# A change to a kernel

A Trainium2 kernel in Tile. Each change is traced through the code before it is run; then its result is given, and at the end why.

## The inputs

From the reference program:

~~~python
D_MODEL = 2048
BATCH = 1
SEQ = 512
DEPTH = 1
D_MIX = D_MODEL
GDN_DK = 128
GDN_DV = 128
GDN_HEADS = (D_MIX // 2) // GDN_DV
GDN_CHUNK = 64
CONV_K = 5
HGRN_DK = 128
HGRN_DV = 128
HGRN_HEADS = (D_MIX - GDN_HEADS * GDN_DV) // HGRN_DV
HGRN_CHUNK = 32
D_FF = -(-8 * D_MODEL // (3 * 256)) * 256
NORM_EPS = 1e-6
GA_QK = GDN_HEADS * GDN_DK
GA_V = GDN_HEADS * GDN_DV
GDN_CONV_CH = 2 * GA_QK + GA_V
HB_K = HGRN_HEADS * HGRN_DK
HB_V = HGRN_HEADS * HGRN_DV
SPLIT_SIZES = (GDN_CONV_CH, GA_V, 2 * GDN_HEADS, 2 * GDN_HEADS, HB_K, 2 * HB_K, HB_V, HB_V)
D_IN = GDN_CONV_CH + GA_V + 4 * GDN_HEADS + 3 * HB_K + 2 * HB_V
kernel_name = "hybrid_gdn_hgrn2_parallel_bidir_block"
_drawn_inputs = setup_inputs
def setup_inputs(seed: int = 0) -> dict:
    key = jax.random.key(seed)
    ks = jax.random.split(key, 16)
    f32 = jnp.float32
    nrm = lambda k, shape, fan_in: jax.random.normal(k, shape, f32) * fan_in ** -0.5
    gain = lambda k, shape: 1.0 + 0.02 * jax.random.normal(k, shape, f32)
    dt = jnp.exp(jax.random.uniform(ks[5], (DEPTH, 2, GDN_HEADS), f32,
                                    np.log(1e-3).astype(np.float32), np.log(0.1).astype(np.float32)))
    return {
        "x": jax.random.normal(ks[0], (BATCH, SEQ, D_MODEL), f32),
        "norm1_w": gain(ks[1], (DEPTH, D_MODEL)),
        "w_in": nrm(ks[2], (DEPTH, D_MODEL, D_IN), D_MODEL),
        "conv_w": nrm(ks[3], (DEPTH, CONV_K, GDN_CONV_CH), CONV_K),
        "gdn_a_log": jnp.log(jax.random.uniform(ks[4], (DEPTH, 2, GDN_HEADS), f32, 1.0, 16.0)),
        "gdn_dt_bias": dt + jnp.log(-jnp.expm1(-dt)),
        "gdn_norm_w": gain(ks[6], (DEPTH, GDN_DV)),
        "hgrn_lb_logits": 0.1 * jax.random.normal(ks[7], (DEPTH + 1, 2, HB_K), f32),
        "hgrn_norm_w": gain(ks[8], (DEPTH, HGRN_DV)),
        "w_out": nrm(ks[9], (DEPTH, D_MIX, D_MODEL), D_MIX),
        "norm2_w": gain(ks[10], (DEPTH, D_MODEL)),
        "w_gate": nrm(ks[11], (DEPTH, D_MODEL, D_FF), D_MODEL),
        "w_up": nrm(ks[12], (DEPTH, D_MODEL, D_FF), D_MODEL),
        "w_down": nrm(ks[13], (DEPTH, D_FF, D_MODEL), D_FF),
        "norm_f_w": gain(ks[14], (D_MODEL,)),
    }
def setup_inputs(seed=0):
    import zlib
    import numpy as np
    out = dict(_drawn_inputs(seed))
    spreads = {}
    factors = {'norm1_w': 3.558,
     'gdn_norm_w': 6.728,
     'hgrn_lb_logits': 21.883,
     'hgrn_norm_w': 58.236,
     'norm2_w': 11.806,
     'norm_f_w': 7.734}
    for name, (base, spread) in spreads.items():
        noise = np.random.default_rng([zlib.crc32(name.encode()), seed]).standard_normal(out[name].shape)
        drawn = base * np.exp(spread * noise) if base else spread * noise
        out[name] = __import__('jax').numpy.asarray(drawn.astype(out[name].dtype))
    for name, factor in factors.items():
        out[name] = (out[name] * factor).astype(out[name].dtype)
    return out
~~~

## The kernel

This version passes the check below. Parts that the changes do not touch are left out, as marked.

~~~python
from contextlib import ExitStack
import numpy as np
import concourse.bass as bass
import concourse.tile as tile
from concourse import mybir
from concourse.masks import make_identity
F32 = mybir.dt.float32
F32R = mybir.dt.float32r
U8 = mybir.dt.uint8
AF = mybir.ActivationFunctionType
ALU = mybir.AluOpType
PSUM = bass.MemoryType.PSUM
DRAM = bass.MemoryType.DRAM
P = 128
T = 512
NT = T // P
D = 2048
KT = D // P
DFF = 5632
H = 8
# ... lines 21 to 25 left out
def shape_constants():
# ... lines 27 to 31 left out
    tri = np.stack([tri_f, tri_b], axis=1)
    sgn = np.concatenate([-np.ones(16), np.ones(16)]).astype(np.float32)[:, None]
    return np.ascontiguousarray(lev), np.ascontiguousarray(tri), sgn
class Block:
    def __init__(self, ctx, tc, a, out):
        self.ctx, self.tc, self.nc, self.a, self.out = ctx, tc, tc.nc, a, out
        self.const = ctx.enter_context(tc.tile_pool(name="const", bufs=1))
        self.dram = ctx.enter_context(tc.tile_pool(name="dram", bufs=1, space=DRAM))
        self.wts = ctx.enter_context(tc.tile_pool(name="wts", bufs=3))
        self.acts = ctx.enter_context(tc.tile_pool(name="acts", bufs=1))
# ... lines 42 to 72 stand in the diff
        nc.vector.memset(self.ones, 1.0)
        self.ones_r = const.tile([P, P], F32R, name="ones_r")
        nc.vector.tensor_copy(out=self.ones_r, in_=self.ones)
        self.eps = const.tile([P, 1], F32, name="eps")
        nc.vector.memset(self.eps, EPS)
        self.qbias = const.tile([P, 1], F32, name="qbias")
        nc.vector.memset(self.qbias, float(np.log(P ** -0.5)))
# ... lines 80 to 85 stand in the diff
        nc.scalar.dma_start(out=lev, in_=a["c_lev"])
        nc.gpsimd.tensor_copy(out=self.lev, in_=lev)
        r1 = tmp.tile([120, P], F32, name="r1")
        nc.scalar.dma_start(out=r1, in_=a["conv_w"][0].rearrange("k (c p) -> (k c) p", p=P))
        r2 = tmp.tile([50, P], F32, name="r2")
        nc.scalar.dma_start(out=r2[0:32], in_=a["hgrn_lb_logits"].rearrange("l d (h p) -> (l d h) p", p=P))
        nc.scalar.dma_start(out=r2[32:48], in_=a["norm2_w"][0].rearrange("(k p) -> k p", p=P))
        nc.scalar.dma_start(out=r2[48:49], in_=a["gdn_norm_w"])
        nc.scalar.dma_start(out=r2[49:50], in_=a["hgrn_norm_w"])
        pt = ps.tile([P, T], F32, name="sc")
        nc.tensor.transpose(out=pt[:, 0:120], in_=r1, identity=self.ident[0:120, 0:120])
        nc.tensor.transpose(out=pt[:, 128:178], in_=r2, identity=self.ident[0:50, 0:50])
        self.convw = const.tile([P, 5, 24], F32, name="convw")
        nc.vector.tensor_copy(out=self.convw.rearrange("p k c -> p (k c)"), in_=pt[:, 0:120])
        self.cols = const.tile([P, 50], F32, name="cols")
        nc.vector.tensor_copy(out=self.cols, in_=pt[:, 128:178])
# ... lines 102 to 107 left out
        nc.vector.tensor_tensor(out=e[:, 0], in0=l0, in1=m, op=ALU.subtract)
        nc.vector.tensor_tensor(out=e[:, 1], in0=l1, in1=m, op=ALU.subtract)
        nc.scalar.activation(out=e, in_=e, func=AF.Exp)
        nc.vector.tensor_tensor(out=m, in0=e[:, 0], in1=e[:, 1], op=ALU.add)
        nc.vector.reciprocal(out=m, in_=m)
        self.lb = const.tile([P, 2, 16], F32, name="lb")
        nc.vector.tensor_tensor(out=self.lb[:, 0], in0=e[:, 0], in1=m, op=ALU.mult)
        nc.vector.tensor_scalar(out=self.lb[:, 1], in0=self.lb[:, 0], scalar1=-1.0, scalar2=1.0, op0=ALU.mult, op1=ALU.add)
    def norm1(self, ps, tmp):
# ... lines 117 to 119 left out
        xv = a["x"][0].rearrange("(t p) d -> t p d", p=P)
        for t in range(NT):
            xt = tmp.tile([P, D], F32, name="x0", bufs=2)
            nc.sync.dma_start(out=xt, in_=xv[t])
# ... lines 124 to 126 left out
            nc.scalar.activation(out=ss[:, 1:2], in_=ss[:, 0:1], func=AF.Ln, scale=1.0 / D, bias=self.eps)
            nc.scalar.activation(out=ss[:, 1:2], in_=ss[:, 1:2], func=AF.Exp, scale=-0.5)
            nc.vector.scalar_tensor_tensor(out=xt, in0=xt, scalar=ss[:, 1:2], in1=w1, op0=ALU.mult, op1=ALU.mult)
            for kq in range(4):
                pt = ps.tile([P, T], F32, name="sc")
                for j in range(4):
                    k = kq * 4 + j
                    nc.tensor.transpose(out=pt[:, j * P:(j + 1) * P], in_=xt[:, k * P:(k + 1) * P], identity=self.ident)
                h = self.hh[:, kq * 4:(kq + 1) * 4, t * P:(t + 1) * P]
                l = self.hl[:, kq * 4:(kq + 1) * 4, t * P:(t + 1) * P]
                pv = pt.rearrange("p (j c) -> p j c", c=P)
                nc.scalar.copy(out=h, in_=pv)
                nc.vector.tensor_tensor(out=l, in0=pv, in1=h.bitcast(F32), op=ALU.subtract)
    def gates_a(self, big, ps, tmp):
        nc, a, const = self.nc, self.a, self.const
# ... lines 142 to 150 left out
        nc.vector.tensor_scalar(out=nega, in0=nega, scalar1=-1.0, scalar2=None, op0=ALU.mult)
        pb = big.tile([P, T], F32, name="big")
        self.project(pb[0:32, :], a["w_in"][0], OFF_BA, self.ah, self.al, n=32)
        v = tmp.tile([32, T], F32, name="ba_v")
        nc.vector.tensor_scalar(out=v, in0=pb[0:32, :], scalar1=sgn, scalar2=dtb, op0=ALU.mult, op1=ALU.add)
        l = tmp.tile([32, T], F32, name="ba_l")
        nc.scalar.activation(out=l, in_=v, func=AF.Abs)
        nc.scalar.activation(out=l, in_=l, func=AF.Exp, scale=-1.0)
        nc.scalar.activation(out=l, in_=l, func=AF.Ln, bias=1.0)
        nc.vector.scalar_tensor_tensor(out=l, in0=v, scalar=0.0, in1=l, op0=ALU.max, op1=ALU.add)
        beta = tmp.tile([16, T], F32, name="ba_b")
        nc.scalar.activation(out=beta, in_=l[0:16], func=AF.Exp, scale=-1.0)
        self.d_beta = self.dram.tile([16, T], F32, name="d_beta")
        nc.sync.dma_start(out=self.d_beta, in_=beta)
        nc.vector.tensor_scalar(out=l, in0=l, scalar1=nega, scalar2=None, op0=ALU.mult)
        pt = ps.tile([P, T], F32, name="sc")
        for c in range(NT):
            nc.tensor.transpose(out=pt[:, c * 32:(c + 1) * 32], in_=l[:, c * P:(c + 1) * P], identity=self.ident[0:32, 0:32])
        g = tmp.tile([P, NT, 32], F32, name="ba_g")
        nc.vector.tensor_copy(out=g.rearrange("p c r -> p (c r)"), in_=pt[:, 0:128])
        pg = ps.tile([P, T], F32, name="sc").rearrange("p (x c r) -> p x c r", x=8, c=NT)
        for c in range(NT):
            for d in range(2):
                nc.tensor.matmul(pg[:, 0, c, d * 8:(d + 1) * 8], lhsT=self.tri[:, d, :], rhs=g[:, c, 16 + d * 8:24 + d * 8],
                                 start=True, stop=True)
            nc.tensor.matmul(pg[:, 1, c, :], lhsT=self.ones, rhs=g[:, c, 16:32], start=True, stop=True)
        self.gcol = const.tile([P, NT, 16], F32, name="gcol")
        self.ngam = const.tile([P, NT, 16], F32, name="ngam")
        self.kdc = const.tile([P, NT, 16], F32, name="kdc")
        self.glast = const.tile([P, NT, 16], F32, name="glast")
        nc.vector.tensor_copy(out=self.gcol, in_=pg[:, 0])
        nc.scalar.activation(out=self.glast, in_=pg[:, 1], func=AF.Exp)
        nc.vector.tensor_tensor(out=self.kdc, in0=pg[:, 1], in1=self.gcol, op=ALU.subtract)
        nc.scalar.activation(out=self.kdc, in_=self.kdc, func=AF.Exp)
        nc.scalar.activation(out=self.ngam, in_=self.gcol, func=AF.Exp)
        nc.vector.tensor_scalar(out=self.ngam, in0=self.ngam, scalar1=-1.0, scalar2=None, op0=ALU.mult)
        pr = ps.tile([P, T], F32, name="sc")
        for c in range(NT):
            nc.tensor.transpose(out=pr[0:16, c * P:(c + 1) * P], in_=self.gcol[:, c, :], identity=self.ident)
        rows = tmp.tile([16, 2, T], F32, name="ba_r")
        nc.vector.tensor_copy(out=rows[:, 0], in_=pr[0:16, :])
# ... lines 192 to 216 stand in the diff
        else:
            nc.scalar.activation(out=rs, in_=rs, func=AF.Exp, scale=-0.5, bias=bias)
        return rs
    def proj_tile(self, col):
        pb = self.psb.tile([P, T], F32, name="big")
        self.project(pb, self.a["w_in"][0], col, self.ah, self.al)
        return pb
    def conv_silu(self, col, out):
        nc = self.nc
        ct = col // P
# ... lines 227 to 258 stand in the diff
        heads = (h0, h0 + 1)
        q, k, vt = {}, {}, {}
        for name, off, dst, bias in (("k", OFF_K, k, None), ("q", OFF_Q, q, self.qbias)):
# ... lines 262 to 273 stand in the diff
            for c in range(NT):
                cs = slice(c * P, (c + 1) * P)
                nc.tensor.matmul(gram[:, cs], lhsT=k[h][:, cs], rhs=k[h][:, cs], start=True, stop=True)
                nc.tensor.matmul(qk[:, cs], lhsT=k[h][:, cs], rhs=q[h][:, cs], start=True, stop=True)
            for d in range(2):
                r = d * 8 + h
                gb = sc.tile([P, NT, P], F32, name="gb", bufs=3)
                nc.sync.dma_start(out=gb.rearrange("p c t -> p (c t)"), in_=self.d_rows[r, 0].partition_broadcast(P))
                nc.gpsimd.tensor_tensor(out=gb, in0=gb, in1=self.gcol[:, :, r:r + 1].broadcast_to([P, NT, P]), op=ALU.subtract)
# ... lines 283 to 293 stand in the diff
                    nc.sync.dma_start(out=d_l[lane + b:lane + 16:4].rearrange("c r j -> r c j"), in_=lt[bs, :, bs])
        ln = sc.tile([64, 32, 32], F32, name="ln", bufs=1)
        nc.sync.dma_start(out=ln.rearrange("p r j -> p (r j)"), in_=d_l.rearrange("p r j -> p (r j)"))
        bl = sc.tile([64, 32], F32, name="bl", bufs=1)
        for hi_, h in enumerate(heads):
            for d in range(2):
                nc.sync.dma_start(out=bl[hi_ * 32 + d * 16:hi_ * 32 + d * 16 + 16],
                                  in_=self.d_beta[d * 8 + h].rearrange("(x i) -> x i", i=32))
        nc.vector.tensor_tensor(out=ln, in0=ln, in1=bl.unsqueeze(2).broadcast_to([64, 32, 32]), op=ALU.mult)
        s = sc.tile([64, 32, 32], F32, name="ls", bufs=1)
        tmp = sc.tile([64, 256], F32, name="lt", bufs=1)
        nc.gpsimd.memset(s, 0.0)
        nc.gpsimd.memset(bass.AP(tensor=s.tensor, offset=s.offset, ap=[list(s.ap[0]), [33, 32]]), 1.0)
        for j in range(31):
            n, m = 31 - j, j + 1
            tv = tmp[:, :n * m].rearrange("p (r j) -> p r j", j=m)
            nc.vector.tensor_tensor(out=tv, in0=ln[:, j + 1:, j:j + 1].broadcast_to([64, n, m]),
                                    in1=s[:, j:j + 1, 0:m].broadcast_to([64, n, m]), op=ALU.mult)
            nc.vector.tensor_tensor(out=s[:, j + 1:, 0:m], in0=s[:, j + 1:, 0:m], in1=tv, op=ALU.subtract)
        bb = bl.unsqueeze(1).broadcast_to([64, 32, 32])
        nc.vector.tensor_tensor(out=s, in0=s, in1=bb, op=ALU.mult)
        nc.scalar.copy(out=ln.rearrange("p r j -> p j r"), in_=s)
# ... lines 316 to 328 stand in the diff
        q64 = sc.tile([P, NT, 64], F32, name="q64", bufs=1)
        nc.gpsimd.memset(q64, 0.0)
        for d in range(2):
            lane = hi_ * 32 + d * 16
            pm = sc.tile([P, NT, P], F32, name=f"P{d}", bufs=1)
            nc.gpsimd.memset(pm, 0.0)
            main, other = (d_s[1 - d], d_s[d])
            for b in range(4):
                bs = slice(b * 32, (b + 1) * 32)
                nc.sync.dma_start(out=pm[bs, :, bs], in_=main[lane + b:lane + 16:4].rearrange("c r j -> r c j"))
            nc.sync.dma_start(out=dia[:, d], in_=other[lane:lane + 16].rearrange("(c b) r j -> (b r) c j", b=4))
            for b in (0, 1) if d == 0 else (2, 3):
                bs = slice(b * 32, (b + 1) * 32)
                nc.sync.dma_start(out=q64[bs, :, (b % 2) * 32:(b % 2) * 32 + 32],
                                  in_=other[lane + b:lane + 16:4].rearrange("c r j -> r c j"))
            Pm.append(pm)
        pf, pb = Pm
        Lf, Lb = L[h, 0], L[h, 1]
        y_ps = pss.tile([P, T], F32, name="sc")[:, :128].rearrange("p (c j) -> p c j", c=NT)
        for c in range(NT):
            for lo in (0, 64):
                l, u = slice(lo, lo + 32), slice(lo + 32, lo + 64)
                nc.tensor.matmul(y_ps[l, c], lhsT=Lf[u, c, l], rhs=pf[u, c, u], start=True, stop=True, tile_position=(lo + 32, lo))
                nc.tensor.matmul(y_ps[u, c], lhsT=Lb[l, c, u], rhs=pb[l, c, l], start=True, stop=True, tile_position=(lo, lo + 32))
        y = sc.tile([P, NT, 64], F32, name="y64", bufs=1)[:, :, 0:32]
        nc.vector.tensor_copy(out=y, in_=y_ps)
        z_ps = pss.tile([P, T], F32, name="sc")[:, :128].rearrange("p (c j) -> p c j", c=NT)
        for c in range(NT):
            for lo in (0, 64):
                l, u = slice(lo, lo + 32), slice(lo + 32, lo + 64)
                nc.tensor.matmul(z_ps[l, c], lhsT=dia[l, 0, c], rhs=y[l, c], start=True, stop=True, tile_position=(lo, lo))
                nc.tensor.matmul(z_ps[u, c], lhsT=dia[u, 1, c], rhs=y[u, c], start=True, stop=True, tile_position=(lo + 32, lo + 32))
        for lo in (0, 64):
            l, u = slice(lo, lo + 32), slice(lo + 32, lo + 64)
            nc.scalar.mul(out=pf[l, :, u], in_=z_ps[l], mul=-1.0)
            nc.scalar.mul(out=pb[u, :, l], in_=z_ps[u], mul=-1.0)
        for c in range(NT):
            nc.vector.transpose(out=q64[32:64, c, 0:32], in_=pf[0:32, c, 32:64])
            nc.vector.transpose(out=q64[64:96, c, 32:64], in_=pb[96:128, c, 64:96])
        l, u = slice(0, 64), slice(64, 128)
        y_ps = pss.tile([P, T], F32, name="sc")[:, :256].rearrange("p (c j) -> p c j", c=NT)
        for c in range(NT):
            nc.tensor.matmul(y_ps[l, c], lhsT=Lf[u, c, l], rhs=pf[u, c, u], start=True, stop=True, tile_position=(64, 0))
            nc.tensor.matmul(y_ps[u, c], lhsT=Lb[l, c, u], rhs=pb[l, c, l], start=True, stop=True, tile_position=(0, 64))
        y6 = sc.tile([P, NT, 64], F32, name="y64", bufs=1)
        nc.vector.tensor_copy(out=y6, in_=y_ps)
        z_ps = pss.tile([P, T], F32, name="sc")[:, :256].rearrange("p (c j) -> p c j", c=NT)
        for c in range(NT):
            nc.tensor.matmul(z_ps[l, c], lhsT=q64[l, c], rhs=y6[l, c], start=True, stop=True, tile_position=(0, 0))
            nc.tensor.matmul(z_ps[u, c], lhsT=q64[u, c], rhs=y6[u, c], start=True, stop=True, tile_position=(64, 64))
# ... lines 379 to 385 stand in the diff
            nc.sync.dma_start(out=g, in_=self.d_rows[d * 8 + h, 1].partition_broadcast(P))
            gbc.append(g)
        o_ps = self.pso.tile([P, T], F32, name="oT")
        S = [None, None]
        first = True
        for step in range(NT):
            for d in range(2):
                r = d * 8 + h
                c = step if d == 0 else NT - 1 - step
                cs = slice(c * P, (c + 1) * P)
                col = lambda t: t[:, c, r:r + 1]
                if step:
                    qd = sc.tile([P, P], F32, name="qd", bufs=2)
                    nc.gpsimd.tensor_tensor(out=qd, in0=q[:, cs], in1=gbc[d][:, cs], op=ALU.mult)
                    ks = pss.tile([P, T], F32, name="sc")[:, :P]
                    nc.tensor.matmul(ks, lhsT=k[:, cs], rhs=S[d], start=True, stop=True)
                    rr = sc.tile([P, P], F32, name="rr", bufs=2)
                    nc.vector.scalar_tensor_tensor(out=rr, in0=ks, scalar=col(self.ngam), in1=vt[:, c], op0=ALU.mult, op1=ALU.add)
                else:
                    rr = vt[:, c]
                w_ps = pss.tile([P, T], F32, name="sc")[:, :P]
                nc.tensor.matmul(w_ps, lhsT=Pm[d][:, c], rhs=rr, start=True, stop=True)
                w = sc.tile([P, P], F32, name="w", bufs=3)
                if step < NT - 1:
                    wk = sc.tile([P, P], F32, name="wk", bufs=2)
                    nc.vector.tensor_scalar(out=wk, in0=w_ps, scalar1=col(self.kdc), scalar2=None, op0=ALU.mult)
                nc.scalar.copy(out=w, in_=w_ps)
                if step < NT - 1:
                    s_ps = pss.tile([P, T], F32, name="sc")[:, :P]
                    nc.tensor.matmul(s_ps, lhsT=kt[:, c], rhs=wk, start=True, stop=True)
                    sn = sc.tile([P, P], F32, name="S", bufs=4)
                    if step:
                        nc.vector.scalar_tensor_tensor(out=sn, in0=S[d], scalar=col(self.glast), in1=s_ps, op0=ALU.mult, op1=ALU.add)
                    else:
                        nc.vector.tensor_copy(out=sn, in_=s_ps)
                last = step == NT - 1 and d == 1
# ... lines 422 to 450 stand in the diff
        nc.gpsimd.tensor_tensor(out=X[:, 1], in0=q, in1=f[:, 1], op=ALU.mult)
        nc.gpsimd.tensor_tensor(out=X[:, 2], in0=q, in1=f[:, 0], op=ALU.mult)
        kc = sc.tile([P, T], F32, name="kc", bufs=2)
        nc.gpsimd.tensor_tensor(out=kc, in0=X[:, 0], in1=X[:, 3], op=ALU.add)
        AT = sc.tile([P, NT, P], F32, name="AT", bufs=1)
        dp = pss.tile([P, T], F32, name="sc")
        for c in range(NT):
            cs = slice(c * P, (c + 1) * P)
            nc.tensor.matmul(dp[:, cs], lhsT=kc[:, cs], rhs=q[:, cs], start=True, stop=True)
        nc.scalar.copy(out=AT.rearrange("p c t -> p (c t)"), in_=dp)
        def halves(base, arr, jump, hs, c0, n):
            return bass.AP(tensor=base.tensor, offset=base.offset + arr * T + c0,
                           ap=[list(base.ap[0]), [2 * hs, n], [jump * T + hs, 2], [1, hs]])
        tot = f
        for li, hs in enumerate(LEVELS):
            kc = sc.tile([P, T], F32, name="kc", bufs=2)
            nc.scalar.copy(out=kc.rearrange("p (n a h) -> p n a h", a=2, h=hs), in_=halves(X, 0, 3, hs, 0, T // (2 * hs)))
            lp = pss.tile([P, T], F32, name="sc")
            for c in range(NT):
                cs = slice(c * P, (c + 1) * P)
                nc.tensor.matmul(lp[:, cs], lhsT=kc[:, cs], rhs=halves(X, 1, 1, hs, c * P, P // (2 * hs)), start=True, stop=True)
            nc.vector.copy_predicated(out=AT, mask=self.lev[:, li:li + 1, :].broadcast_to([P, NT, P]),
                                      data=lp.rearrange("p (c t) -> p c t", c=NT))
# ... lines 474 to 486 stand in the diff
        kft = []
        for d, arr in ((0, 0), (1, 3)):
            pt = pss.tile([P, T], F32, name="sc")
            rng = range(0, 3) if d == 0 else range(1, 4)
            for c in rng:
                nc.tensor.transpose(out=pt[:, c * P:(c + 1) * P], in_=X[:, arr, c * P:(c + 1) * P], identity=self.ident)
            kt = sc.tile([P, NT, P], F32, name="kc", bufs=2)
            nc.scalar.copy(out=kt[:, rng[0]:rng[-1] + 1].rearrange("p c d -> p (c d)"), in_=pt[:, rng[0] * P:(rng[-1] + 1) * P])
            kft.append(kt)
        first = True
        for step in range(NT):
            for d in range(2):
                c = step if d == 0 else NT - 1 - step
                cs = slice(c * P, (c + 1) * P)
                if d == 0:
                    nc.tensor.matmul(o_ps[:, cs], lhsT=vt[:, c], rhs=AT[:, c], start=first, stop=False, skip_group_check=True)
                    first = False
                last = step == NT - 1 and d == 1
                if step:
                    nc.tensor.matmul(o_ps[:, cs], lhsT=S[d], rhs=X[:, 2 if d == 0 else 1, cs], start=False, stop=last, skip_group_check=True)
# ... lines 507 to 513 stand in the diff
                        nc.vector.tensor_copy(out=sn, in_=s_ps)
                    S[d] = sn
        self.finish(o_ps, self.whb, H + h)
    def mixers(self):
        tc = self.tc
        self.d_y = self.dram.tile([2 * H, P, T], F32, name="d_y")
        self.d_g = self.dram.tile([2 * H, P, T], F32, name="d_g")
        self.hh = self.acts.tile([P, KT, T], F32R, name="hi")
        self.hl = self.acts.tile([P, KT, T], F32R, name="lo")
        self.ah = [self.hh[:, k] for k in range(KT)]
# ... lines 524 to 531 stand in the diff
                self.gates_a(self.psb, self.pss, tmp)
            self.sc = st.enter_context(tc.tile_pool(name="sc", bufs=1))
            pend = []
            for g in range(4):
                self.gdn_pair(2 * g)
                for p in pend:
                    self.gate(*p)
                for i in range(2):
# ... lines 540 to 544 left out
    def out_proj(self, psb, late, xb):
        nc, tc, a = self.nc, self.tc, self.a
        yh = self.acts.tile([P, KT, T], F32R, name="hi")
        yl = self.acts.tile([P, KT, T], F32R, name="lo")
        for k in range(KT):
            yt = late.tile([P, T], F32, name="yt", bufs=2)
            nc.scalar.dma_start(out=yt, in_=self.d_y[k])
            gt = late.tile([P, T], F32, name="gt", bufs=2)
            nc.scalar.dma_start(out=gt, in_=self.d_g[k])
            nc.gpsimd.tensor_tensor(out=yt, in0=yt, in1=gt, op=ALU.mult)
            self.split_act(yt, yh[:, k], yl[:, k])
        xv = a["x"][0].rearrange("(t p) d -> t p d", p=P)
        self.x1 = [xb.tile([P, D], F32, name=f"x1_{t}") for t in range(NT)]
        for t in range(NT):
            nc.scalar.dma_start(out=self.x1[t], in_=xv[t])
        self.gh = xb.tile([P, KT, T], F32R, name="x1h")
        self.gl = xb.tile([P, KT, T], F32R, name="x1l")
        ss = xb.tile([P, NT, 4], F32, name="ss2")
        wv = a["w_out"][0].rearrange("(kt p) n -> p kt n", p=P)
        for dc in range(4):
# ... lines 565 to 578 stand in the diff
                nc.scalar.activation(out=junk, in_=self.x1[t][:, ds_], func=AF.Square, accum_out=ss[:, t, dc:dc + 1])
            for j in range(4):
                k = dc * 4 + j
                pt = psb.tile([P, T], F32, name="big")
                for t in range(NT):
                    nc.tensor.transpose(out=pt[:, t * P:(t + 1) * P], in_=self.x1[t][:, k * P:(k + 1) * P], identity=self.ident)
                w2 = self.w2[:, k:k + 1]
                nc.scalar.activation(out=self.gh[:, k], in_=pt, func=AF.Copy, scale=w2)
                nc.vector.scalar_tensor_tensor(out=self.gl[:, k], in0=pt, scalar=w2, in1=self.gh[:, k].bitcast(F32),
                                               op0=ALU.mult, op1=ALU.subtract)
        r2 = xb.tile([P, NT], F32, name="r2")
        nc.vector.tensor_reduce(out=r2, in_=ss, axis=mybir.AxisListType.X, op=ALU.add)
        nc.scalar.activation(out=r2, in_=r2, func=AF.Ln, scale=1.0 / D, bias=self.eps)
        nc.scalar.activation(out=r2, in_=r2, func=AF.Exp, scale=-0.5)
        pr = psb.tile([P, T], F32, name="big")
        dg = late.tile([P, T], F32, name="yt", bufs=2)
        for t in range(NT):
            nc.vector.tensor_scalar(out=dg[:, t * P:(t + 1) * P], in0=self.ident, scalar1=r2[:, t:t + 1], scalar2=None, op0=ALU.mult)
            nc.tensor.matmul(pr[:, t * P:(t + 1) * P], lhsT=self.ones, rhs=dg[:, t * P:(t + 1) * P], start=True, stop=True)
        self.rbc = xb.tile([P, T], F32, name="rbc")
        nc.scalar.copy(out=self.rbc, in_=pr)
    FF_BLOCKS = (16, 16, 12)
    def ffn(self, psb, xb, tb):
        nc, a = self.nc, self.a
        gh = [self.gh[:, k] for k in range(KT)]
        gl = [self.gl[:, k] for k in range(KT)]
        wv = a["w_down"][0].rearrange("(kt p) n -> p kt n", p=P)
        ss = xb.tile([P, NT, 4], F32, name="ss3")
        f0 = 0
        for bi, nb in enumerate(self.FF_BLOCKS):
            final = bi == len(self.FF_BLOCKS) - 1
            th = self.acts.tile([P, KT, T], F32R, name="hi")
            tl = self.acts.tile([P, KT, T], F32R, name="lo")
            for i in range(nb):
                col = (f0 + i) * P
                pg = psb.tile([P, T], F32, name="big")
                self.project(pg, a["w_gate"][0], col, gh, gl)
                pu = psb.tile([P, T], F32, name="big")
                self.project(pu, a["w_up"][0], col, gh, gl)
                g = tb.tile([P, T], F32, name="g", bufs=2)
                nc.vector.tensor_tensor(out=g, in0=pg, in1=self.rbc, op=ALU.mult)
                nc.scalar.activation(out=g, in_=g, func=AF.Silu)
                u = tb.tile([P, T], F32, name="u", bufs=2)
                nc.vector.tensor_tensor(out=u, in0=pu, in1=self.rbc, op=ALU.mult)
                nc.gpsimd.tensor_tensor(out=g, in0=g, in1=u, op=ALU.mult)
                self.split_act(g, th[:, i], tl[:, i])
            for dc in range(4):
# ... lines 626 to 639 stand in the diff
                        junk = tb.tile([P, T], F32, name="u", bufs=2)
                        nc.scalar.activation(out=junk, in_=self.x1[t][:, ds_], func=AF.Square, accum_out=ss[:, t, dc:dc + 1])
            f0 += nb
        wf = []
        for i in range(2):
# ... lines 645 to 650 stand in the diff
            nc.vector.tensor_reduce(out=r[:, 0:1], in_=ss[:, t], axis=mybir.AxisListType.X, op=ALU.add)
            nc.scalar.activation(out=r[:, 1:2], in_=r[:, 0:1], func=AF.Ln, scale=1.0 / D, bias=self.eps)
            nc.scalar.activation(out=r[:, 1:2], in_=r[:, 1:2], func=AF.Exp, scale=-0.5)
            for dc in range(4):
                ds_ = slice(dc * 512, (dc + 1) * 512)
                nc.vector.scalar_tensor_tensor(out=self.x1[t][:, ds_], in0=self.x1[t][:, ds_], scalar=r[:, 1:2], in1=wf[dc],
                                               op0=ALU.mult, op1=ALU.mult)
                nc.sync.dma_start(out=ov[t][:, ds_], in_=self.x1[t][:, ds_])
    def run(self):
# ... lines 660 to 662 left out
        with ExitStack() as st:
            psb = st.enter_context(tc.tile_pool(name="psb2", bufs=8, space=PSUM))
            xb = st.enter_context(tc.tile_pool(name="xb", bufs=1))
            with tc.tile_pool(name="late", bufs=1) as late:
                self.out_proj(psb, late, xb)
            tb = st.enter_context(tc.tile_pool(name="tb", bufs=1))
# ... lines 669 to 671 left out
def kernel(**inputs):
# ... lines 673 to 675 left out
    lev, tri, sgn = shape_constants()
    host = {n: np.ascontiguousarray(inputs[n]) for n in _INS}
    host.update(c_lev=lev, c_tri=tri, c_sgn=sgn)
# ... lines 679 to 684 left out
~~~

## The check

Each version is built for the chip and then run in the instruction-level simulator with its race detector on. The run must end, and the outputs must be finite and agree with the reference within bounds. A version can fail by a data race, a semaphore race, a deadlock, NaN or inf, wrong values, a read of memory that it has not written, or a refusal by the build. The simulator fills memory that was never written with NaN and refuses most reads of bytes that still belong to an earlier tile. Tile gives a tile its slot at its first write; tiles of one tag take their slots in the order in which the code first writes them, while other ready work may be reordered; a deadlock over slots is found when the kernel is built.

## Change 1, to the kernel above

~~~diff
--- before.py
+++ after.py
@@ -42,31 +42,37 @@
     def split_chunk(self, src, kn, n):
         nc = self.nc
         raw = self.wts.tile([P, 1024], F32, name="raw", bufs=2)[:, :kn * n].rearrange("p (k n) -> p k n", n=n)
-        hi = self.wts.tile([P, 1024], F32R, name="whi", bufs=3)[:, :kn * n].rearrange("p (k n) -> p k n", n=n)
-        lo = self.wts.tile([P, 1024], F32R, name="wlo", bufs=3)[:, :kn * n].rearrange("p (k n) -> p k n", n=n)
         with self.tc.high_priority(offset=self.whead):
             nc.sync.dma_start(out=raw, in_=src)
-            nc.scalar.copy(out=hi, in_=raw)
-            nc.vector.tensor_tensor(out=lo, in0=raw, in1=hi.bitcast(F32), op=ALU.subtract)
-        return hi, lo
+        res = []
+        half = max(kn // 2, 1)
+        for k0 in range(0, kn, half):
+            hi = self.wts.tile([P, 512], F32R, name="whi", bufs=4)[:, :half * n].rearrange("p (k n) -> p k n", n=n)
+            lo = self.wts.tile([P, 512], F32R, name="wlo", bufs=4)[:, :half * n].rearrange("p (k n) -> p k n", n=n)
+            with self.tc.high_priority(offset=self.whead):
+                nc.scalar.copy(out=hi, in_=raw[:, k0:k0 + half])
+                nc.vector.tensor_tensor(out=lo, in0=raw[:, k0:k0 + half], in1=hi.bitcast(F32), op=ALU.subtract)
+            res += [(hi[:, k], lo[:, k]) for k in range(half)]
+        return res
     whead = 2000
+    ehead = 1500
     def project(self, ps, w, col, ah, al, n=P):
         nc = self.nc
         v = w.rearrange("(kt p) n -> p kt n", p=P)
         kc = 8
         for k0 in range(0, KT, kc):
-            hi, lo = self.split_chunk(v[:, k0:k0 + kc, col:col + n], kc, n)
-            for kk in range(kc):
+            for kk, (hi, lo) in enumerate(self.split_chunk(v[:, k0:k0 + kc, col:col + n], kc, n)):
                 k = k0 + kk
-                nc.tensor.matmul(ps, lhsT=hi[:, kk, :], rhs=ah[k], start=(k == 0), stop=False)
-                nc.tensor.matmul(ps, lhsT=hi[:, kk, :], rhs=al[k], start=False, stop=False)
-                nc.tensor.matmul(ps, lhsT=lo[:, kk, :], rhs=ah[k], start=False, stop=(k == KT - 1))
+                nc.tensor.matmul(ps, lhsT=hi, rhs=ah[k], start=(k == 0), stop=False)
+                nc.tensor.matmul(ps, lhsT=hi, rhs=al[k], start=False, stop=False)
+                nc.tensor.matmul(ps, lhsT=lo, rhs=ah[k], start=False, stop=(k == KT - 1))
     def split_act(self, src, hi, lo):
         nc = self.nc
         nc.scalar.copy(out=hi, in_=src)
         nc.vector.tensor_tensor(out=lo, in0=src, in1=hi.bitcast(F32), op=ALU.subtract)
     def constants(self):
         nc, a, const = self.nc, self.a, self.const
+        nc.scalar.preload_act_table_set("natural_log_exp_and_others")
         self.ident = const.tile([P, P], F32, name="ident")
         make_identity(nc, self.ident)
         self.ones = const.tile([P, P], F32, name="ones")
@@ -80,6 +86,8 @@
         self.lev = const.tile([P, len(LEVELS), P], U8, name="lev")
         self.tri = const.tile([P, 2, P], F32, name="tri")
         nc.scalar.dma_start(out=self.tri, in_=a["c_tri"])
+        self.trim = const.tile([P, 2, P], U8, name="trim")
+        nc.gpsimd.tensor_copy(out=self.trim, in_=self.tri)
     def small_columns(self, ps, tmp):
         nc, a, const = self.nc, self.a, self.const
         lev = tmp.tile([P, len(LEVELS), P], F32, name="levf")
@@ -192,25 +200,25 @@
         nc.scalar.activation(out=rows[:, 1], in_=rows[:, 0], func=AF.Exp)
         self.d_rows = self.dram.tile([16, 2, T], F32, name="d_rows")
         nc.sync.dma_start(out=self.d_rows, in_=rows)
-    def sigmoid(self, src, name="sg"):
-        nc = self.nc
-        s = self.sc.tile([P, T], F32, name="sg", bufs=3)
+    def sigmoid(self, src, name):
+        nc = self.nc
+        s = self.sc.tile([P, T], F32, name=name, bufs=2)
         nc.scalar.activation(out=s, in_=src, func=AF.Exp, scale=-1.0)
         nc.scalar.activation(out=s, in_=s, func=AF.Ln, bias=1.0)
         nc.scalar.activation(out=s, in_=s, func=AF.Exp, scale=-1.0)
         return s
-    def rsqrt_sum(self, src, scale, bias):
-        nc = self.nc
-        sq = self.sc.tile([P, T], F32, name="sg", bufs=3)
+    def rsqrt_sum(self, src, scale, bias, name, pool):
+        nc = self.nc
+        sq = self.sc.tile([P, T], F32, name=name, bufs=2)
         nc.scalar.activation(out=sq, in_=src, func=AF.Square)
-        sh = self.sc.tile([P, T], F32R, name="sqh", bufs=1)
-        sl = self.sc.tile([P, T], F32R, name="sql", bufs=1)
+        sh = self.sc.tile([P, T], F32R, name=name + "h", bufs=1)
+        sl = self.sc.tile([P, T], F32R, name=name + "l", bufs=1)
         nc.scalar.copy(out=sh, in_=sq)
         nc.vector.tensor_tensor(out=sl, in0=sq, in1=sh.bitcast(F32), op=ALU.subtract)
-        ps = self.pss.tile([P, T], F32, name="sc")
+        ps = pool.tile([P, T], F32, name="sc")
         nc.tensor.matmul(ps, lhsT=self.ones_r, rhs=sh, start=True, stop=False)
         nc.tensor.matmul(ps, lhsT=self.ones_r, rhs=sl, start=False, stop=True)
-        rs = self.sc.tile([P, T], F32, name="sg", bufs=3)
+        rs = self.sc.tile([P, T], F32, name=name, bufs=2)
         nc.scalar.activation(out=rs, in_=ps, func=AF.Ln, scale=scale, bias=self.eps)
         if bias is None:
             nc.scalar.activation(out=rs, in_=rs, func=AF.Exp, scale=-0.5)
@@ -227,32 +235,33 @@
         pb = self.proj_tile(col)
         acc = self.sc.tile([P, T], F32, name="cacc", bufs=2)
         w = lambda j: self.convw[:, j, ct:ct + 1]
-        nc.scalar.activation(out=acc, in_=pb, func=AF.Copy, scale=w(2))
-        for j in (0, 1, 3, 4):
-            s = j - 2
-            o = slice(max(0, -s), T - max(0, s))
-            i = slice(max(0, s), T - max(0, -s))
-            nc.vector.scalar_tensor_tensor(out=acc[:, o], in0=pb[:, i], scalar=w(j), in1=acc[:, o], op0=ALU.mult, op1=ALU.add)
-        sg = self.sigmoid(acc)
+        with self.tc.high_priority(offset=self.ehead):
+            nc.scalar.activation(out=acc, in_=pb, func=AF.Copy, scale=w(2))
+            for j in (0, 1, 3, 4):
+                s = j - 2
+                o = slice(max(0, -s), T - max(0, s))
+                i = slice(max(0, s), T - max(0, -s))
+                nc.vector.scalar_tensor_tensor(out=acc[:, o], in0=pb[:, i], scalar=w(j), in1=acc[:, o], op0=ALU.mult, op1=ALU.add)
+        sg = self.sigmoid(acc, "fa")
         nc.gpsimd.tensor_tensor(out=out, in0=acc, in1=sg, op=ALU.mult)
-    def to_tokens(self, src, dst):
-        nc = self.nc
-        pt = self.pss.tile([P, T], F32, name="sc")
+    def to_tokens(self, src, dst, pool):
+        nc = self.nc
+        pt = pool.tile([P, T], F32, name="sc")
         for c in range(NT):
             nc.tensor.transpose(out=pt[:, c * P:(c + 1) * P], in_=src[:, c * P:(c + 1) * P], identity=self.ident)
         nc.scalar.copy(out=dst.rearrange("p c d -> p (c d)"), in_=pt)
     def finish(self, o_ps, wcol, k):
         nc = self.nc
-        rs = self.rsqrt_sum(o_ps, 1.0 / P, None)
-        yn = self.sc.tile([P, T], F32, name="yn", bufs=2)
-        nc.vector.scalar_tensor_tensor(out=yn, in0=o_ps, scalar=wcol, in1=rs, op0=ALU.mult, op1=ALU.mult)
-        nc.sync.dma_start(out=self.d_y[k], in_=yn)
+        rs = self.rsqrt_sum(o_ps, 1.0 / P, None, "fin", self.pss)
+        nc.vector.scalar_tensor_tensor(out=rs, in0=o_ps, scalar=wcol, in1=rs, op0=ALU.mult, op1=ALU.mult)
+        nc.sync.dma_start(out=self.d_y[k], in_=rs)
     def gate(self, col, silu, k):
         nc = self.nc
         pb = self.proj_tile(col)
-        sg = self.sigmoid(pb)
-        if silu:
-            nc.vector.tensor_tensor(out=sg, in0=pb, in1=sg, op=ALU.mult)
+        with self.tc.high_priority(offset=self.ehead):
+            sg = self.sigmoid(pb, "gt")
+            if silu:
+                nc.vector.tensor_tensor(out=sg, in0=pb, in1=sg, op=ALU.mult)
         nc.sync.dma_start(out=self.d_g[k], in_=sg)
     def gdn_pair(self, h0):
         nc, sc, pss = self.nc, self.sc, self.pss
@@ -262,12 +271,12 @@
             for h in heads:
                 t = sc.tile([P, T], F32, name=name, bufs=2)
                 self.conv_silu(off + h * P, t)
-                rs = self.rsqrt_sum(t, 1.0, bias)
+                rs = self.rsqrt_sum(t, 1.0, bias, "fa", self.psf)
                 nc.vector.tensor_tensor(out=t, in0=t, in1=rs, op=ALU.mult)
                 dst[h] = t
         d_l = self.dram.tile([64, 32, 32], F32, name="d_l", bufs=2)
         d_s = self.dram.tile([2, 64, 32, 32], F32, name="d_s", bufs=2)
-        L, A = {}, {}
+        L = {}
         for hi_, h in enumerate(heads):
             gram = pss.tile([P, T], F32, name="sc")
             qk = pss.tile([P, T], F32, name="sc")
@@ -283,11 +292,11 @@
                 nc.scalar.activation(out=gb, in_=gb, func=AF.Abs)
                 nc.scalar.activation(out=gb, in_=gb, func=AF.Exp, scale=-1.0)
                 lt = sc.tile([P, NT, P], F32, name="L", bufs=4)
-                nc.vector.tensor_tensor(out=lt.rearrange("p c t -> p (c t)"), in0=gram, in1=gb.rearrange("p c t -> p (c t)"), op=ALU.mult)
-                at = sc.tile([P, NT, P], F32, name="A", bufs=4)
-                nc.vector.tensor_tensor(out=at.rearrange("p c t -> p (c t)"), in0=qk, in1=gb.rearrange("p c t -> p (c t)"), op=ALU.mult)
-                nc.gpsimd.tensor_tensor(out=at, in0=at, in1=self.tri[:, d:d + 1, :].broadcast_to([P, NT, P]), op=ALU.mult)
-                L[h, d], A[h, d] = lt, at
+                nc.scalar.copy(out=lt.rearrange("p c t -> p (c t)"), in_=gram)
+                nc.vector.copy_predicated(out=lt, mask=self.trim[:, d:d + 1, :].broadcast_to([P, NT, P]),
+                                          data=qk.rearrange("p (c t) -> p c t", c=NT))
+                nc.gpsimd.tensor_tensor(out=lt, in0=lt, in1=gb, op=ALU.mult)
+                L[h, d] = lt
                 lane = hi_ * 32 + d * 16
                 for b in range(4):
                     bs = slice(b * 32, (b + 1) * 32)
@@ -316,13 +325,13 @@
         nc.sync.dma_start(out=d_s[0].rearrange("p r j -> p (r j)"), in_=s.rearrange("p r j -> p (r j)"))
         nc.sync.dma_start(out=d_s[1].rearrange("p r j -> p (r j)"), in_=ln.rearrange("p r j -> p (r j)"))
         for h in heads:
-            v = sc.tile([P, T], F32, name="v", bufs=2)
+            v = sc.tile([P, T], F32, name="v", bufs=1)
             self.conv_silu(OFF_V + h * P, v)
             vt[h] = sc.tile([P, NT, P], F32, name="vt", bufs=2)
-            self.to_tokens(v, vt[h])
+            self.to_tokens(v, vt[h], self.psf)
         for hi_, h in enumerate(heads):
-            self.gdn_chain(h, hi_, q[h], k[h], vt[h], L, A, d_s)
-    def gdn_chain(self, h, hi_, q, k, vt, L, A, d_s):
+            self.gdn_chain(h, hi_, q[h], k[h], vt[h], L, d_s)
+    def gdn_chain(self, h, hi_, q, k, vt, L, d_s):
         nc, sc, pss = self.nc, self.sc, self.pss
         Pm = []
         dia = sc.tile([P, 2, NT, 32], F32, name="dia", bufs=1)
@@ -379,7 +388,12 @@
         nc.scalar.mul(out=pf[l, :, u], in_=z_ps[l], mul=-1.0)
         nc.scalar.mul(out=pb[u, :, l], in_=z_ps[u], mul=-1.0)
         kt = sc.tile([P, NT, P], F32, name="kt", bufs=1)
-        self.to_tokens(k, kt)
+        self.to_tokens(k, kt, pss)
+        A = []
+        for d in range(2):
+            at = sc.tile([P, NT, P], F32, name=f"A{d}", bufs=1)
+            nc.gpsimd.tensor_tensor(out=at, in0=L[h, d], in1=self.tri[:, d:d + 1, :].broadcast_to([P, NT, P]), op=ALU.mult)
+            A.append(at)
         gbc = []
         for d in range(2):
             g = sc.tile([P, T], F32, name="gb", bufs=3)
@@ -422,29 +436,32 @@
                 if step:
                     nc.tensor.matmul(o_ps[:, cs], lhsT=S[d], rhs=qd, start=first, stop=False, skip_group_check=True)
                     first = False
-                nc.tensor.matmul(o_ps[:, cs], lhsT=w, rhs=A[h, d][:, c], start=first, stop=last, skip_group_check=True)
+                nc.tensor.matmul(o_ps[:, cs], lhsT=w, rhs=A[d][:, c], start=first, stop=last, skip_group_check=True)
                 first = False
                 if step < NT - 1:
                     S[d] = sn
         self.finish(o_ps, self.wga, h)
     def hgrn_head(self, h):
-        nc, sc, pss = self.nc, self.sc, self.pss
+        nc, sc, pss = self.nc, self.sc, self.psh
         pb = self.proj_tile(OFF_QB + h * P)
-        sg = self.sigmoid(pb)
-        q = sc.tile([P, T], F32, name="qb", bufs=1)
-        nc.vector.tensor_tensor(out=q, in0=pb, in1=sg, op=ALU.mult)
+        with self.tc.high_priority(offset=self.ehead):
+            sg = self.sigmoid(pb, "fb")
+            q = sc.tile([P, T], F32, name="qb", bufs=1)
+            nc.vector.tensor_tensor(out=q, in0=pb, in1=sg, op=ALU.mult)
         f = sc.tile([P, 2, T], F32, name="f", bufs=1)
         for d, off in enumerate((OFF_FF, OFF_FB)):
             pb = self.proj_tile(off + h * P)
-            sg = self.sigmoid(pb)
+            with self.tc.high_priority(offset=self.ehead):
+                sg = self.sigmoid(pb, "fb")
             r = d * 8 + h
             nc.vector.tensor_scalar(out=f[:, d], in0=sg, scalar1=self.lb[:, 1, r:r + 1], scalar2=self.lb[:, 0, r:r + 1],
                                     op0=ALU.mult, op1=ALU.add)
         pb = self.proj_tile(OFF_I + h * P)
-        v = sc.tile([P, T], F32, name="v", bufs=2)
-        nc.scalar.copy(out=v, in_=pb)
-        vt = sc.tile([P, NT, P], F32, name="vtb", bufs=1)
-        self.to_tokens(v, vt)
+        v = sc.tile([P, T], F32, name="vb", bufs=1)
+        with self.tc.high_priority(offset=self.ehead):
+            nc.scalar.copy(out=v, in_=pb)
+        vt = sc.tile([P, NT, P], F32, name="vtb", bufs=2)
+        self.to_tokens(v, vt, self.psf)
         X = sc.tile([P, 4, T], F32, name="X", bufs=1)
         nc.vector.tensor_scalar(out=X[:, 0], in0=f[:, 0], scalar1=-1.0, scalar2=1.0, op0=ALU.mult, op1=ALU.add)
         nc.vector.tensor_scalar(out=X[:, 3], in0=f[:, 1], scalar1=-1.0, scalar2=1.0, op0=ALU.mult, op1=ALU.add)
@@ -474,13 +491,12 @@
             nb = T // (2 * hs)
             tv = tot.rearrange("p d (n a) -> p d n a", a=2)
             xv = X.rearrange("p x (n a h) -> p x n a h", a=2, h=hs)
-            eng = nc.gpsimd
-            eng.tensor_tensor(out=xv[:, 0:2, :, 0, :], in0=xv[:, 0:2, :, 0, :],
+            nc.vector.tensor_tensor(out=xv[:, 0:2, :, 0, :], in0=xv[:, 0:2, :, 0, :],
                               in1=tv[:, :, :, 1:2].broadcast_to([P, 2, nb, hs]), op=ALU.mult)
-            eng.tensor_tensor(out=xv[:, 2:4, :, 1, :], in0=xv[:, 2:4, :, 1, :],
+            nc.vector.tensor_tensor(out=xv[:, 2:4, :, 1, :], in0=xv[:, 2:4, :, 1, :],
                               in1=tv[:, :, :, 0:1].broadcast_to([P, 2, nb, hs]), op=ALU.mult)
             nt = sc.tile([P, 2, nb], F32, name=f"tot{hs}", bufs=1)
-            eng.tensor_tensor(out=nt, in0=tv[:, :, :, 0], in1=tv[:, :, :, 1], op=ALU.mult)
+            nc.gpsimd.tensor_tensor(out=nt, in0=tv[:, :, :, 0], in1=tv[:, :, :, 1], op=ALU.mult)
             tot = nt
         o_ps = self.pso.tile([P, T], F32, name="oT")
         S = [None, None]
@@ -507,7 +523,7 @@
                 if step < NT - 1:
                     s_ps = pss.tile([P, T], F32, name="sc")[:, :P]
                     nc.tensor.matmul(s_ps, lhsT=kft[d][:, c], rhs=vt[:, c], start=True, stop=True)
-                    sn = sc.tile([P, P], F32, name="S", bufs=4)
+                    sn = sc.tile([P, P], F32, name="Sb", bufs=4)
                     if step:
                         nc.vector.scalar_tensor_tensor(out=sn, in0=S[d], scalar=tot[:, d, c:c + 1], in1=s_ps, op0=ALU.mult, op1=ALU.add)
                     else:
@@ -524,8 +540,10 @@
         self.al = [self.hl[:, k] for k in range(KT)]
         with ExitStack() as st:
             self.psb = st.enter_context(tc.tile_pool(name="psb", bufs=2, space=PSUM))
-            self.pss = st.enter_context(tc.tile_pool(name="pss", bufs=4, space=PSUM))
-            self.pso = st.enter_context(tc.tile_pool(name="pso", bufs=2, space=PSUM))
+            self.pss = st.enter_context(tc.tile_pool(name="pss", bufs=2, space=PSUM))
+            self.psh = st.enter_context(tc.tile_pool(name="psh", bufs=2, space=PSUM))
+            self.psf = st.enter_context(tc.tile_pool(name="psf", bufs=1, space=PSUM))
+            self.pso = st.enter_context(tc.tile_pool(name="pso", bufs=1, space=PSUM))
             with tc.tile_pool(name="tmp0", bufs=1) as tmp:
                 self.norm1(self.pss, tmp)
                 self.small_columns(self.pss, tmp)
@@ -565,14 +583,13 @@
             ds_ = slice(dc * 512, (dc + 1) * 512)
             ps = [psb.tile([P, T], F32, name="big") for _ in range(NT)]
             for k0 in range(0, KT, 2):
-                hi, lo = self.split_chunk(wv[:, k0:k0 + 2, ds_], 2, 512)
-                for kk in range(2):
+                for kk, (hi, lo) in enumerate(self.split_chunk(wv[:, k0:k0 + 2, ds_], 2, 512)):
                     k = k0 + kk
                     for t in range(NT):
                         cs = slice(t * P, (t + 1) * P)
-                        nc.tensor.matmul(ps[t], lhsT=yh[:, k, cs], rhs=hi[:, kk], start=(k == 0), stop=False)
-                        nc.tensor.matmul(ps[t], lhsT=yh[:, k, cs], rhs=lo[:, kk], start=False, stop=False)
-                        nc.tensor.matmul(ps[t], lhsT=yl[:, k, cs], rhs=hi[:, kk], start=False, stop=(k == KT - 1))
+                        nc.tensor.matmul(ps[t], lhsT=yh[:, k, cs], rhs=hi, start=(k == 0), stop=False)
+                        nc.tensor.matmul(ps[t], lhsT=yh[:, k, cs], rhs=lo, start=False, stop=False)
+                        nc.tensor.matmul(ps[t], lhsT=yl[:, k, cs], rhs=hi, start=False, stop=(k == KT - 1))
             for t in range(NT):
                 nc.vector.tensor_tensor(out=self.x1[t][:, ds_], in0=ps[t], in1=self.x1[t][:, ds_], op=ALU.add)
                 junk = late.tile([P, T], F32, name="yt", bufs=2)
@@ -626,14 +643,13 @@
                 ds_ = slice(dc * 512, (dc + 1) * 512)
                 ps = [psb.tile([P, T], F32, name="big") for _ in range(NT)]
                 for k0 in range(0, nb, 2):
-                    hi, lo = self.split_chunk(wv[:, f0 + k0:f0 + k0 + 2, ds_], 2, 512)
-                    for kk in range(2):
+                    for kk, (hi, lo) in enumerate(self.split_chunk(wv[:, f0 + k0:f0 + k0 + 2, ds_], 2, 512)):
                         k = k0 + kk
                         for t in range(NT):
                             cs = slice(t * P, (t + 1) * P)
-                            nc.tensor.matmul(ps[t], lhsT=th[:, k, cs], rhs=hi[:, kk], start=(k == 0), stop=False)
-                            nc.tensor.matmul(ps[t], lhsT=th[:, k, cs], rhs=lo[:, kk], start=False, stop=False)
-                            nc.tensor.matmul(ps[t], lhsT=tl[:, k, cs], rhs=hi[:, kk], start=False, stop=(k == nb - 1))
+                            nc.tensor.matmul(ps[t], lhsT=th[:, k, cs], rhs=hi, start=(k == 0), stop=False)
+                            nc.tensor.matmul(ps[t], lhsT=th[:, k, cs], rhs=lo, start=False, stop=False)
+                            nc.tensor.matmul(ps[t], lhsT=tl[:, k, cs], rhs=hi, start=False, stop=(k == nb - 1))
                 for t in range(NT):
                     nc.vector.tensor_tensor(out=self.x1[t][:, ds_], in0=ps[t], in1=self.x1[t][:, ds_], op=ALU.add)
                     if final:
@@ -645,6 +661,7 @@
             w = self.wts.tile([P, 1024], F32, name="raw", bufs=2)
             nc.scalar.dma_start(out=w, in_=a["norm_f_w"][i * 1024:(i + 1) * 1024].partition_broadcast(P))
             wf += [w[:, 0:512], w[:, 512:1024]]
+        self.tc.keep_in_program_order(nc.scalar.preload_act_table_set("natural_log_exp_and_others"))
         ov = self.out.rearrange("(t p) d -> t p d", p=P)
         for t in range(NT):
             r = xb.tile([P, 2], F32, name="rf", bufs=4)
~~~

### Trace

1. Hunks in order.
 - `split_chunk`/`project`: "raw" stays [P,1024]×2; "whi" and "wlo" go from [P,1024]×3 to [P,512]×4, and a list of (hi, lo) pairs is returned.
 - `constants`: a table preload, and a new const tile `trim` (U8, [P,2,P]).
 - `sigmoid`/`rsqrt_sum`: tag "sg" (3) splits into "fa", "fb", "gt", "fin" (2 each); "sqh"/"sql" become "fah"/"fal"/"finh"/"finl"; the PSUM pool becomes an argument.
 - `conv_silu`, `to_tokens`, `finish`, `gate`: priorities, pool arguments, "yn" removed.
 - `gdn_pair`: one tile `lt` merges gram and qk under `trim`; "A" (4) goes; "v" drops to 1.
 - `gdn_chain`: tiles "A0", "A1" are made from `L`.
 - `hgrn_head`: pool `psh`, tags "vb", "vtb" (2), "Sb"; two multiplies move to the vector engine.
 - `mixers`: five PSUM pools. `out_proj`/`ffn`: new loop form, plus a late table preload.

2. Weight chunks. In `project`, kn=8, n=128: half=4, k0=0 and 4, each tile holding 4·128=512 columns. The list has 8 pairs, so k runs 0–7 and then 8–15; `start=(k == 0)` and `stop=(k == KT - 1)` each hit once. For n=32, 4·32=128 columns are used. In `out_proj`, kn=2, n=512: half=1, two tiles of 512. With four slots, two chunks of pairs are live at most, and matmuls consume them in code order. Closed.

3. PSUM. psb 2 + pss 2 + psh 2 + psf 1 + pso 1 = 8 banks of 2 KiB; the Trainium skill's PSUM page gives 8 per partition. Could the smaller pools starve? `gram` and `qk` hold both pss slots, but inside that head loop nothing else asks for pss: `rsqrt_sum(t, 1.0, bias, "fa", self.psf)` ran before it. In the chain, `ks` is read into `rr` before `w_ps` is needed, and `w_ps` is read into `wk` and `w` before `s_ps` is needed with a slot free. `finish` takes one pss slot while `o_ps` is in pso. In `hgrn_head`, `dp`, `lp`, `pt`, `s_ps` are each drained by their next reader. Closed.

4. Tags "fa" and "fin" with two slots. A pass writes sg, sq, rs. The third takes sg's slot, freed by `in0=acc, in1=sg`, which precedes sq because sq squares that result. The next sg takes sq's slot, freed by the `sl` subtract. In `finish`, rs is overwritten in place elementwise and then stored. Closed.

5. The merged `lt`. `nc.scalar.copy` fills all of it from `gram`, then `copy_predicated` replaces the elements where `trim[:, d]` is 1 with `qk`, and `gb` multiplies everything. One PSUM tensor input on the vector instruction, the mask in SBUF, and the gpsimd multiply has SBUF operands only, so engine access is legal. Which half is replaced? `gcol` is tri.T @ g, so an inclusive forward sum needs tri[s,t]=1 for s≤t at d=0, and the backward one s≥t at d=1. The lines constructing `tri_f`, `tri_b` are left out, but these sums and A's use as rhs require that orientation.

6. Who reads `lt` outside that half? `Lf[u, c, l]` is s>t at d=0: gram. `Lb[l, c, u]` is s<t at d=1: gram. Both hold. The diagonal blocks go out for both directions by `in_=lt[bs, :, bs]` with r the partition. The solve then reads `ln[:, j + 1:, j:j + 1]` in all 64 lanes, hence row r>j. For d=0 that is s>t, gram. For d=1 it is also s>t, which lies in the s≥t half: it now holds qk. The earlier code had gram·gb there, symmetric in s and t, so the lower half served both directions. Is d=1 perhaps stored transposed? `main, other = (d_s[1 - d], d_s[d])` uses s itself as the transposed inverse for d=1, which confirms that its lower half is solved; no line transposes the block on the way. At j=0, r=1, backward lanes receive k_1·q_0 scaled by about 0.088 instead of k_1·k_0. The backward inverse blocks are wrong, with finite values.

7. A tiles. `A = L·tri` keeps qk·gb on the masked half, same as the former A. `rhs=A[d][:, c]` matches the list index. Closed.

8. SBUF space. Several tags split, so the growth is formed first. Removed from sc: sg 6144, sqh+sql 4096, yn 4096, A 8192, one v 2048 = 24576. Added: fa group 8192, fin group 8192, gt 4096, fb 4096, vb 2048, one vtb 2048, A0+A1 4096, Sb 2048 = 34816. wts falls from 32768 to 24576. trim adds 256. Net: +10240 − 8192 + 256 = +2304 bytes per partition.

9. The total while sc is open, alongside const, wts and acts.
 - const: ident, ones, ones_r 1536; eps, qbias padded 64; lev with seven levels (hs 1 to 64) 896; tri 1024; trim 256; convw 480; cols 224; lb 128; gcol, ngam, kdc, glast 1024: 5632.
 - acts: hi and lo, 65536. wts: 24576.
 - sc, front part: fa, fin, gt, fb 24576; cacc 4096; k, q 8192; gb 6144; L 8192; ln, ls 8192; bl 128; lt 1024; v 2048; vt 4096: 66688.
 - sc, chain: dia 1024; q64 1024; P0, P1 4096; y64 1024; kt 2048; A0, A1 4096; qd, rr, wk 3072; w 1536; S 2048: 19968.
 - sc, hgrn: qb 2048; f 4096; vb 2048; vtb 4096; X 8192; kc 4096; AT 2048; the seven tot tiles 8·508=4064; Sb 2048: 32736.
 - sc total 119392; everything 215136 bytes.

10. The limit. The Trainium skill's SBUF page gives 224 KiB active less 16 KiB of DMA descriptor scratch, about 208 KiB: 212992 bytes. The new total is 2144 over. Does the passing version disagree with this count? 215136 − 2304 = 212832, which is 160 bytes below the limit, so it fits and the constants agree. With seven levels, left-out lines could only add tiles; they cannot lower the sum. No sc tile can share the acts space, since `self.hh` and `self.hl` feed every projection while sc is open.

11. HGRN multiplies on the vector engine have SBUF operands in place, each updating disjoint halves of `X`; `nt` on gpsimd reads `tv` and writes a new tile. The wait edges come from tile tracking. The final preload precedes the Ln and Exp of the output norm. Nothing further here.

12. Weighing. Two faults stand. The pools need 215136 bytes where about 212992 are available, which ends the build before any instruction runs. Behind it, the backward diagonal blocks solve with qk in place of gram, which would give finite wrong values if the allocator had more room than the stated figure. The space fault is met first; the forecast is a refused build, with wrong values as the alternative.

Verdict before the run: the build refuses it (chance of passing: 5 in 100).

### Result

The version was refused by the build.

~~~text
ValueError: Not enough space for pool "sc" with 116.59375 kb per partition, max_allocated=0 in MemoryType.SB. There was 114.34375 kb per partition left
  Pool allocated at kernel.py:551
  line 698, in kernel: with tile.TileContext(nc) as tc, ExitStack() as ctx:
~~~

## Trying a fix

Steps 8 to 10 found this: pool "sc" needs 116.59375 kb, the step's 119392 bytes, against 114.34375 kb left, so 2304 bytes are missing. Computing A inside L frees 4096. Step 6's `qk` in backward blocks is mended by sending diagonals before the predicated write.

~~~diff
--- before.py
+++ after.py
@@ -294,6 +294,4 @@
                 lt = sc.tile([P, NT, P], F32, name="L", bufs=4)
                 nc.scalar.copy(out=lt.rearrange("p c t -> p (c t)"), in_=gram)
-                nc.vector.copy_predicated(out=lt, mask=self.trim[:, d:d + 1, :].broadcast_to([P, NT, P]),
-                                          data=qk.rearrange("p (c t) -> p c t", c=NT))
                 nc.gpsimd.tensor_tensor(out=lt, in0=lt, in1=gb, op=ALU.mult)
                 L[h, d] = lt
@@ -302,4 +300,6 @@
                     bs = slice(b * 32, (b + 1) * 32)
                     nc.sync.dma_start(out=d_l[lane + b:lane + 16:4].rearrange("c r j -> r c j"), in_=lt[bs, :, bs])
+                nc.vector.tensor_tensor(out=gb.rearrange("p c t -> p (c t)"), in0=qk, in1=gb.rearrange("p c t -> p (c t)"), op=ALU.mult)
+                nc.vector.copy_predicated(out=lt, mask=self.trim[:, d:d + 1, :].broadcast_to([P, NT, P]), data=gb)
         ln = sc.tile([64, 32, 32], F32, name="ln", bufs=1)
         nc.sync.dma_start(out=ln.rearrange("p r j -> p (r j)"), in_=d_l.rearrange("p r j -> p (r j)"))
@@ -392,5 +392,5 @@
         A = []
         for d in range(2):
-            at = sc.tile([P, NT, P], F32, name=f"A{d}", bufs=1)
+            at = L[h, d]
             nc.gpsimd.tensor_tensor(out=at, in0=L[h, d], in1=self.tri[:, d:d + 1, :].broadcast_to([P, NT, P]), op=ALU.mult)
             A.append(at)
~~~

Pool "sc" falls to 112.59375 kb, 1.75 kb under what was left. The diagonal blocks now leave while `lt` is gram times `gb` everywhere; `qk` times `gb` enters afterwards. The multiply by `tri` overwrites `L` only after the `Lf` and `Lb` matmuls, and the four "L" slots live until the output matmuls, as "A" once did. The remaining risk is a fault that the refused build still hides, such as a slot deadlock in the smaller PSUM pools. Chance of passing: 84 in 100.

The patched version passed the check.

The run confirms that pool "sc" fits and that the values agree with the reference; the patched version was not run on a chip. The patch cures the space fault. The reordering of the diagonal stores was not tested alone. The patch gives up the separate "A0" and "A1", so the "L" slots stay taken longer, and brings back a vector multiply of `qk`. Sharing "fah"/"fal" with "finh"/"finl" would also free 4096 bytes.

## Why change 1 failed

The message sets the rule: a pool must fit in what the open pools leave. Before the change the fit was exact, with no byte to spare, and nothing but the tags, their bufs and the tile sizes protected it.

The second fault has its own rule: the solve reads rows below the diagonal in all 64 lanes, so every diagonal block stored to `d_l` needs `gram` there. The old `lt` held `gram` times `gb` on both sides of the diagonal. No run shows the values that this fault alone would give.

On a chip. The build refuses this version, so no program exists and nothing reaches a chip.

The trace in hindsight. The forecast was right. Step 10 decided it, on the sums of steps 8 and 9; step 9's sc total and step 8's net growth both hold.

False numbers, both in step 10: "2144 over" is 2304, and "160 bytes below the limit" is 0 for the version before the change, since 119392 − 10240 = 109152 and 117088 − 8192 + 256 = 109152. The 160 bytes lie in the limit that step 10 took, not in the tiles: step 9's const sum 5632, acts 65536 and wts 24576, with the 117088 left, come to 212832; step 9's seven levels rested on left-out lines.

The refusal settles the space question. It does not test step 6, which rested on the left-out `tri_f` and `tri_b`. The patched version mends that fault together with the space, so its pass is consistent with step 6 and does not prove it.

To carry over. When a change adds or splits tags, or alters bufs or tile shapes, add up the bytes gained and lost in every open pool, and compare the net with the room the previous version left.
